# A change to a kernel

A Trainium2 kernel in raw Bass. Each change is traced through the code before it is run; then its result is given, and at the end why.

## The inputs

From the reference program:

~~~python
D_MODEL = 1024
BATCH = 1
SEQ = 256
DEPTH = 2
PLE_DIM = 256
N_MIXERS = 2
D_FF = 2816
FFN_HALF = 0.5
MLA_HEADS = 16
MLA_Q_RANK = 512
MLA_KV_RANK = 256
MLA_NOPE = 64
MLA_ROPE = 32
MLA_V = 64
ROPE_THETA = 10000.0
FOX_HEADS = 16
FOX_HEAD_DIM = 64
Q_BLOCK = 128
EPS = 1e-6
N_MLA_LAYERS = (DEPTH + N_MIXERS - 1) // N_MIXERS
N_FOX_LAYERS = DEPTH // N_MIXERS
DEPTH_2 = 1
CHUNK = 64
CONV_A_GROUPS = 8
CONV_A_GROUP_DIM = D_MODEL // 16
CONV_A_DIM = CONV_A_GROUPS * CONV_A_GROUP_DIM
CONV_A_WIDTH = 3
DN_HEADS = 4
DN_HEAD_DIM = D_MODEL // 8
DN_DIM = DN_HEADS * DN_HEAD_DIM
DN_CONV_WIDTH = 4
MIX_DIM = CONV_A_DIM + DN_DIM
IN_PROJ_DIM = 3 * CONV_A_DIM + 4 * DN_DIM + 2 * DN_HEADS
N_GROUPS = 4
EXPERTS_PER_GROUP = 8
N_EXPERTS = N_GROUPS * EXPERTS_PER_GROUP
TOP_K = 2
EXPERT_FF = D_MODEL // 2
MOE_BLOCK = 128
_drawn_inputs = setup_inputs
def setup_inputs(seed=0):
    out = dict(first_inputs(seed))
    for name, value in second_inputs(seed + 1).items():
        if name != "x":
            out[name + "_2"] = value
    return out
def setup_inputs(seed=0):
    import zlib
    import numpy as np
    out = dict(_drawn_inputs(seed))
    spreads = {}
    factors = {'dn_norm_g_2': 3.085, 'conv_a_norm_g_2': 2.703, 'ffn_norm_g_2': 2.696}
    for name, (base, spread) in spreads.items():
        noise = np.random.default_rng([zlib.crc32(name.encode()), seed]).standard_normal(out[name].shape)
        drawn = base * np.exp(spread * noise) if base else spread * noise
        out[name] = __import__('jax').numpy.asarray(drawn.astype(out[name].dtype))
    for name, factor in factors.items():
        out[name] = (out[name] * factor).astype(out[name].dtype)
    return out
~~~

## The kernel

This version passes the check below. Parts that the changes do not touch are left out, as marked.

~~~python
from contextlib import ExitStack
import numpy as np
import concourse.bass as bass
from concourse import mybir
P = 128
T = 256
D = 1024
KD = D // P
DEPTH = 2
FF = 2816
FFC = FF // P
PLE = 256
# ... lines 13 to 20 left out
CAP = 32
QUAD = P // CAP
# ... lines 23 to 124 left out
def two_block_kernel(nc, xT, pT, pos, par, weights, experts, out):
    with ExitStack() as ctx:
# ... lines 127 to 235 left out
        def turned_part(part):
            return B[2 + part][:, :].rearrange("p (m s) -> p m s", s=P)[:, :, 0:CAP]
# ... lines 238 to 245 left out
        dve_step = sem("dve_step")
# ... lines 247 to 278 left out
        rt_ready, rt_max, rt_exp, rt_gate, rt_rows, rt_diag = (
            sem("rt_ready"), sem("rt_max"), sem("rt_exp"), sem("rt_gate"), sem("rt_rows"), sem("rt_diag"))
# ... lines 281 to 356 left out
        def _(pool):
# ... lines 358 to 367 left out
            for i in range(1 - QUAD, QUAD):
                st.link(nc.gpsimd.affine_select(out=stack[:], in_=stack[:], compare_op=ALU.not_equal, fill=1.0,
                                                base=CAP * i, pattern=[[-1, P]], channel_multiplier=1))
# ... lines 371 to 391 left out
        def _(pe):
# ... lines 393 to 890 left out
            pe.wait_ge(rt_gate, 1)
# ... lines 892 to 927 left out
            def moe_gathered():
# ... lines 929 to 937 left out
                def gate_up(r, x, at):
# ... lines 939 to 941 left out
                    s0 = CAP * (x % QUAD)
                    for half in range(2):
                        for i in range(2):
                            arrived(r, at + 2 * half + i)
                        for part in range(2):
                            for k in range(4 * half, 4 * half + 4):
                                g = CAP * (k % QUAD)
                                expert_mm(B[part][g:g + CAP, :], gathered[:, k, s0:s0 + CAP],
# ... lines 950 to 958 left out
                def down(r, x, at):
                    s0 = CAP * (x % QUAD)
                    pe.wait_ge(ex_act, r * QUAD + x + 1)
                    for m in range(EC):
                        if m % 2 == 0:
                            arrived(r, at + m // 2)
                        for half in range(2):
                            expert_mm(B[4 + half][s0:s0 + CAP, :], act[:, 0, m * CAP:(m + 1) * CAP],
# ... lines 967 to 1000 left out
                last = NE // QUAD - 1
                gate_up(0, 0, 0)
                turn_parts(0, 0)
                quad(0, first=True)
                opening[0] = False
                with pe.Fori(1, last) as r:
                    quad(r)
                quad(last, last=True)
                pe.wait_ge(y_act, last + 1)
                pe.wait_ge(y_dve, last + 1)
                pe.wait_ge(slots_T_in, last + 1)
                scatter(last, 0, B[6:8])
                scatter(last, 1, B[4:6])
            def moe_dense():
                for k in range(KD):
                    for c in range(2):
                        ins = nc.tensor.transpose(OUTB[k // 2][:, (k % 2) * T + c * P:(k % 2) * T + (c + 1) * P],
                                                  h_tok[:, c, k * P:(k + 1) * P], ident[:])
                ins.then_inc(back_turned, 1)
                pe.wait_ge(back_in, 1)
                pe.wait_ge(rt_gate, 2)
                late = [0]
                opening[0] = True
                def arrived_dense(r, n):
                    place, uses = place_of(n)
                    pe.wait_ge(moe_in[place], r * 16 + 16 * uses)
                def mul(o, l, r, start, inc=None, by=1):
                    ins = nc.tensor.matmul(o, l, r, start=start, stop=True, skip_group_check=True)
                    if inc is not None:
                        ins.then_inc(inc, by)
                    elif late[0]:
                        ins.then_inc(dense_used, late[0])
                        late[0] = 0
                def expert(r, e0, n0, first=False, start=False, last=False):
                    base = r * (2 * EC) + e0 * EC
                    down0 = n0 + (0 if last else 4)
                    for i in range(0 if last else 4):
                        arrived_dense(r, n0 + i)
                    for i in range(0 if first else 2):
                        arrived_dense(r, down0 + i)
                    for m in range(EC):
                        if m == 1 and not last:
                            pe.wait_ge(rt_diag, r * 2 + (e0 + 1))
                            for c in range(2):
                                ins = nc.tensor.matmul(B[2 + e0 % 2][:, c * P:(c + 1) * P], ones[:], dense_diag[:, e0 % 2, c * P:(c + 1) * P],
                                                       start=True, stop=True, skip_group_check=True)
                                if start and c == 0:
                                    ins.then_inc(moe_free, 4)
                                if c:
                                    ins.then_inc(rt_rows, 1)
                        if not last:
                            if not first or m >= 2:
                                pe.wait_ge(act_ready, base + (m - 1))
                            for part in range(2):
                                for k in range(KD):
                                    mul(B[m % 2][:, part * T:(part + 1) * T], four_tiles(n0, 8 * k + 4 * part + m, 1),
                                        dense_x[:, k, :], k == 0 and part == 0,
                                        gu_ready if part == 1 and k == KD - 1 else None)
                        if not first:
                            pe.wait_ge(act_ready, base + (m + 1 - EC))
                            for o in range(KD):
                                end = o == KD - 1
                                mul(OUTB[o // 2][:, (o % 2) * T:(o % 2 + 1) * T], four_tiles(down0, 8 * m + o, 1),
                                    dense_act[:, m, :], start and m == 0 and o % 2 == 0,
                                    (moe_free if m == EC - 1 else dense_used) if end else None,
                                    (2 if last else 6) if m == EC - 1 else 1)
                            if m == EC - 1:
                                late[0] = 1
                expert(0, 0, 0, first=True)
                expert(0, 1, 4, start=True)
                expert(0, 2, 10)
                expert(0, 3, 16)
                opening[0] = False
                with pe.Fori(1, NE // 2 - 1) as r:
                    expert(r, 2, 10)
                    expert(r, 3, 16)
                    assert late[0]
                expert(NE // 2 - 1, 2, 10, last=True)
                late[0] = 0
                nc.tensor.transpose(B[0][:, 0:P], ident[:], ident[:]).then_inc(acc_ready, 1)
# ... lines 1081 to 1087 stand in the diff
            norm_sums("final", KD)
            assert owed[0] <= 1
        @block.scalar
        def _(act_e):
            st = Steps(act_e, act_step)
            def squares(name, src, nk, src_sem, counts):
                for i in range(nk // 2):
                    act_e.wait_ge(src_sem, counts(i))
                    nc.scalar.activation(sq[:, 2 * i:2 * i + 2, :], src[:, 2 * i:2 * i + 2, :],
                                         ACT.Square).then_inc(norm_sq, 1)
                nc.scalar.preload_act_table_set("natural_log")
            def root(name, dim):
                n = NORM[name]
                act_e.wait_ge(norm_sum, n + 1)
                st.link(nc.scalar.activation(lnv[:, n % 2, 0:T], sums_bank(name)[:, 0:T], ACT.Ln, bias=eps_col[:, 0:1],
                                             scale=1.0 / dim))
                nc.scalar.activation(rstd[:, n % 2, :], lnv[:, n % 2, 0:T], ACT.Exp, scale=-0.5).then_inc(norm_rstd, 1)
            def norm(name, src, nk, dim, src_sem, counts):
                squares(name, src, nk, src_sem, counts)
                root(name, dim)
            def updates(name):
                product = {"ffn2_0": "mla_o", "ffn2_1": "fox_o", "ffn_2": "mix_out"}.get(name)
                if product:
                    return lin_free, lambda i: LIN[product] + i + 1
                return h_ready, lambda i: H_AT[name] + i + 1
            def residual_norm(name):
                norm(name, h[:], KD, D, *updates(name))
            def pair_squares(first, ready, src):
                for j in range(2):
                    g = first + j
                    act_e.wait_ge(*ready)
                    if g >= 2:
                        act_e.wait_ge(hn_sum, g - 1)
                    nc.scalar.activation(sqh[:, g % 2, :, :].rearrange("p a t -> p (a t)"), src(j), ACT.Square).then_inc(hn_sq, 1)
            def group_roots(groups, banks, dim):
                for g, bank in zip(groups, banks):
                    act_e.wait_ge(hn_sum, g + 1)
                    st.done(nc.scalar.activation(lnv[:, g % 2, :], B[bank][:, :], ACT.Ln, bias=eps_col[:, 0:1],
                                                 scale=1.0 / dim))
                st.settled()
                for g in groups:
                    if g >= 2:
                        act_e.wait_ge(hn_done, g - 1)
                    nc.scalar.activation(rsh[:, g % 2, :], lnv[:, g % 2, :], ACT.Exp, scale=-0.5).then_inc(hn_rs, 1)
            def high_part(n, reg=0, wait=True, done=high_in):
                act_e.wait_ge(slot_in[n % RING], reg * 16 + 16 * (n // RING + 1))
                if wait:
                    act_e.wait_ge(ring_free, reg * RING + (n - 1))
                lo, hi = held_tiles(n)
                nc.scalar.activation(high_of(n)[:, lo * P:hi * P], ring[:, n % RING, lo * P:hi * P],
                                     ACT.Copy).then_inc(done, 1)
            def first_high_part(name):
                high_part(PLAN[name], wait=False, done=first_high)
            def x_high_pair(name, i):
                act_e.wait_ge(*pair_ready(name, i))
                for k in (2 * i, 2 * i + 1):
                    nc.scalar.activation(x_hi[:, k, :], h[:, k, :], ACT.Copy, scale=col("g_" + name, k)).then_inc(x_high, 1)
            def square_pair(i):
                nc.scalar.activation(h_sq[i], h[:, 2 * i:2 * i + 2, :].rearrange("p a t -> p (a t)"),
                                     ACT.Square).then_inc(norm_sq, 1)
            def pair_ready(name, i):
                if name == "ffn1_0":
                    return x_in, 16
                at, count = updates(name)
                return at, count(i)
            def ffn_inputs(name):
                nc.scalar.preload_act_table_set("natural_log")
                for i in range(KD // 2):
                    x_high_pair(name, i)
                    square_pair(i)
                high_part(PLAN[name] + 2, wait=False)
            def dense_ffn(name, follower=None):
                base = PLAN[name]
                root(name, D)
                nc.scalar.preload_act_table_set("silu_and_others")
                def silu_part(c, b, reg=0):
                    act_e.wait_ge(gate_scaled, reg + (GU[name] + c + 1))
                    nc.scalar.activation(expg[:, b, :], gate_r[:, b, :], ACT.Silu).then_inc(sig_ready, 1)
                silu_part(0, 0)
                for j in range(RING):
# ... lines 1168 to 1428 left out
                    nc.scalar.preload_act_table_set("silu_and_others")
                    high_part(mix + 6)
                if i == 2:
                    high_part(mix + 7)
                if i == 3:
                    conv_silu(3, 2)
                    nc.scalar.preload_act_table_set("natural_log")
                    high_part(mix + 8)
                if i == 5:
                    high_part(mix + 9)
                    pair_squares(HN["conv_a"], (hn_src, 1), lambda j: flat_pair(y_a, 2 * j))
                if i == 6:
                    group_roots([HN["conv_a"], HN["conv_a"] + 1], [4, 5], 64)
            nc.scalar.preload_act_table_set("silu_and_others")
            act_e.wait_ge(lin_free, L + 14)
            nc.scalar.activation(z_gate, z_gate, ACT.Silu).then_inc(silu_e, 1)
            nc.scalar.preload_act_table_set("natural_log")
            for c in range(2):
                g = HN["dn_o"] + c
                act_e.wait_ge(hn_src, 2 + c)
                act_e.wait_ge(hn_sum, g - 1)
                nc.scalar.activation(sqh[:, g % 2, :, :].rearrange("p a t -> p (a t)").rearrange("p (n t) -> p n t", t=P),
                                     convt[:, :, c * P:(c + 1) * P], ACT.Square).then_inc(hn_sq, 1)
                group_roots([g], [3 - c], 128)
                if c == 0:
                    nc.scalar.preload_act_table_set("natural_log")
            nc.scalar.preload_act_table_set("natural_log_exp_and_others")
            for i in range(KD // 2):
                act_e.wait_ge(*pair_ready("ffn_2", i))
                for k in (2 * i, 2 * i + 1):
                    nc.scalar.activation(hn[:, k, :], h[:, k, :], ACT.Copy, scale=col("g_ffn_2", k)).then_inc(norm_out, 1)
                square_pair(i)
            act_e.wait_ge(norm_sum, NORM["ffn_2"] + 1)
            st.link(nc.scalar.activation(lnv[:, 1, 0:2], B[7][:, 0:2], ACT.Ln, bias=eps_col[:, 0:1], scale=1.0 / D))
            nc.scalar.activation(mix_r, lnv[:, 1, 0:2], ACT.Exp, scale=-0.5).then_inc(norm_rstd, 1)
            act_e.wait_ge(mix_sharp, 3)
            def gate_exps(i):
                act_e.wait_ge(rt_max, i + 1)
                c0, n, d0 = ((40, 4, 44), (200, 1, 201))[i]
                for c in range(2):
                    ins = nc.scalar.activation(route[:, c, d0:d0 + n], route[:, c, c0:c0 + n], ACT.Exp, scale=mix_r[:, c:c + 1])
                ins.then_inc(rt_exp, 1)
            gate_exps(0)
            act_e.wait_ge(turn_h, 1)
            for half in range(2):
                for c in range(2):
                    ins = nc.scalar.activation(h_tok[:, c, 512 * half:512 * (half + 1)], turned_tokens(c, half)[:, :], ACT.Copy,
                                               scale=mix_r[:, c:c + 1])
            ins.then_inc(h_tok_in, 1)
            gate_exps(1)
            def moe_gathered():
                def gathered_half(r):
                    act_e.wait_ge(gather_sum, r * 2 + 2)
                    nc.scalar.activation(gathered[:, 4:8, :].rearrange("p k s -> p (k s)"), B[7][:, :],
                                         ACT.Copy).then_inc(gather_act, 1)
                def gate_part(r, x):
                    act_e.wait_ge(ex_gu, r * QUAD + x + 1)
                    nc.scalar.activation(partial[:, 0, :], B[0][:, :], ACT.Copy).then_inc(part_in[0], 1)
                def gate_silu(r, x):
                    act_e.wait_ge(ex_turned, r * QUAD + x + 1)
                    nc.scalar.activation(expg[:, 0, 0:P].rearrange("p (m s) -> p m s", s=CAP), turned_part(0),
                                         ACT.Silu).then_inc(ex_silu, 1)
                def quad(r, last=False):
                    for e in range(QUAD):
                        done = last and e == QUAD - 1
                        if not done:
                            gate_part(r, e + 1)
                        if e == 2 and not last:
                            gathered_half(r + 1)
                        if e == QUAD - 1:
                            act_e.wait_ge(ex_down, r + 1)
                            nc.scalar.activation(y_slots[:, 512:1024], B[5][:, :], ACT.Copy).then_inc(y_act, 1)
                        if not done:
                            gate_silu(r, e + 1)
                gathered_half(0)
                gate_part(0, 0)
                gate_silu(0, 0)
                with act_e.Fori(0, NE // QUAD - 1) as r:
                    quad(r)
                quad(NE // QUAD - 1, last=True)
# ... lines 1509 to 1515 stand in the diff
                    for j in range(2):
                        act_e.wait_ge(gu_ready, r * 2 + (GU["moe"] + j + 1))
                        nc.scalar.activation(expg[:, j, :], B[j][:, 0:T], ACT.Silu).then_inc(sig_ready, 1)
            residual_norm("final")
        @block.vector
        def _(dve):
            st = Steps(dve, dve_step)
            V = nc.vector
            def norm_apply(name, src, nk, gain, dst):
                n = NORM[name]
                dve.wait_ge(norm_rstd, n + 1)
                for k in range(nk):
                    ins = V.scalar_tensor_tensor(out=dst[:, k, :], in0=src[:, k, :], scalar=col(gain, k),
                                                 in1=rstd[:, n % 2, :], op0=ALU.mult, op1=ALU.mult)
                    ins.then_inc(norm_out, 1)
            def add_residual(bank, i, scale, inc):
                hh = h[:, 2 * i:2 * i + 2, :].rearrange("p a t -> p (a t)")
                ins = V.scalar_tensor_tensor(out=hh, in0=bank[:, :], scalar=scale, in1=hh, op0=ALU.mult, op1=ALU.add)
                if inc is not None:
                    ins.then_inc(inc, 1)
                return ins
            def low_tiles(n, lo, hi):
                cols = slice(lo * P, hi * P)
                return V.tensor_tensor(ring_lo[:, n % RING, cols], ring[:, n % RING, cols],
                                       high_of(n)[:, cols].bitcast(F32), ALU.subtract)
            def low_part(name, c, reg=0, between=None):
                n = PLAN[name] + c
                dve.wait_ge(high_in, reg * RING + (SPLIT_AT[name] + c))
                lo, hi = held_tiles(n)
                if between:
                    low_tiles(n, lo, 18)
                    between()
                    lo = 18
                low_tiles(n, lo, hi).then_inc(low_in, 1)
            def first_low_part(name):
                dve.wait_ge(first_high, FIRST[name] + 1)
                low_tiles(PLAN[name], *held_tiles(PLAN[name])).then_inc(first_low, 1)
            def silu_times_up(b, wait_sig, at, reg, gate_row, to, used=None):
                dve.wait_ge(sig_ready, wait_sig)
                V.tensor_tensor(gate_r[:, b, :], B[b][:, T:2 * T], expg[:, b, :], ALU.mult).then_inc(glu_step, 1)
                dve.wait_ge(glu_step, reg + (at + 1))
                if used is not None:
                    dve.wait_ge(dense_used, used)
                V.tensor_tensor(to, gate_r[:, b, :], gate_row, ALU.mult).then_inc(act_ready, 1)
            def x_low_pair(name, i):
                for k in (2 * i, 2 * i + 1):
                    dve.wait_ge(x_high, X_AT[name] + k + 1)
                    V.scalar_tensor_tensor(out=x_lo[:, k, :], in0=h[:, k, :], scalar=col("g_" + name, k),
                                           in1=x_hi[:, k, :].bitcast(F32), op0=ALU.mult,
                                           op1=ALU.subtract).then_inc(x_low, 1)
            def add_square(name, i):
                dve.wait_ge(norm_sq, SQ_AT[name] + i + 1)
                ins = V.tensor_tensor(h_sq[0], h_sq[0], h_sq[i], ALU.add)
                if i == KD // 2 - 1:
                    ins.then_inc(norm_part, 1)
                else:
                    st.link(ins)
            def add_squares(name):
                for i in range(1, KD // 2):
                    add_square(name, i)
            def dense_ffn(name, follower=None, product=None):
                f, gu0 = FFNS.index(name), GU[name]
                n = NORM[name]
                if name == "ffn1_0":
                    low_part(name, 1)
                    low_part(name, 2)
                def halves(bank):
                    return bank[:, :].rearrange("p (a t) -> p t a", a=2)
                def scaled_gate(c, b, reg=0):
                    dve.wait_ge(gu_ready, reg + (gu0 + c + 1))
                    V.tensor_reduce(gate_r[:, b, :], halves(GATE[b]), AXX, ALU.add).then_inc(gate_sum, 1)
                    dve.wait_ge(gate_sum, reg + (gu0 + c + 1))
                    V.tensor_tensor(gate_r[:, b, :], gate_r[:, b, :], rstd[:, n % 2, :], ALU.mult).then_inc(gate_scaled, 1)
                def act_part(c, b, reg=0):
                    i = gu0 + c
                    V.tensor_reduce(act[:, b, :], halves(UP[b]), AXX, ALU.add).then_inc(glu_step, 1)
                    dve.wait_ge(glu_step, reg * 4 + (4 * i + 1))
                    V.tensor_tensor(act[:, b, :], act[:, b, :], rstd[:, n % 2, :], ALU.mult).then_inc(glu_step, 1)
                    dve.wait_ge(sig_ready, reg + (i + 1))
                    dve.wait_ge(glu_step, reg * 4 + (4 * i + 2))
# ... lines 1596 to 2131 left out
            V.tensor_tensor(R(320, 32), R(128, 32), R(160, 32), ALU.add).then_inc(rt_gate, 1)
# ... lines 2133 to 2136 left out
            dve.wait_ge(rt_gate, 1)
            st.link(V.tensor_tensor(R(0, 32), B[3][:, 0:2 * NE].rearrange("p (c e) -> p c e", e=NE), R(320, 32), ALU.mult))
            st.link(V.tensor_scalar(R(0, 32), R(0, 32), -1.0, CAP + 1.0, ALU.mult, ALU.add))
            def of_expert(lo, c, r):
                quad = route[:, c, bass.ds(r * QUAD + lo, QUAD)]
                return quad.rearrange("p (e a) -> p e a", a=1).to_broadcast([P, QUAD, CAP])
            def of_quad(t, c):
                return t[:, c, :].rearrange("p (e s) -> p e s", s=CAP)
            def take_slots(r):
                for c in range(2):
                    ins = V.tensor_tensor(of_quad(slots, c), rep(col("first_wins", 0, CAP), QUAD), of_expert(0, c, r),
                                          ALU.is_equal)
                ins.then_inc(slots_in, 1)
            take_slots(0)
            dve.wait_ge(rt_exp, 2)
            st.link(V.tensor_reduce(R(202, 1), R(44, 4), AXX, ALU.add))
            st.link(V.tensor_scalar_add(R(203, 1), R(201, 1), 1.0))
            st.link(V.tensor_tensor(R(202, 1), R(202, 1), R(203, 1), ALU.mult))
            st.link(V.reciprocal(R(204, 1), R(202, 1)))
            st.link(V.tensor_tensor(R(205, 1), R(204, 1), R(201, 1), ALU.mult))
            st.done(V.tensor_tensor(R(64, 32), R(128, 32), wide(204, 32), ALU.mult))
            st.link(V.tensor_tensor(R(96, 32), R(160, 32), wide(205, 32), ALU.mult))
            V.tensor_tensor(R(288, 32), R(64, 32), R(96, 32), ALU.add).then_inc(rt_gate, 1)
            def moe_gathered():
                def gathered_half(r):
                    dve.wait_ge(gather_sum, r * 2 + 1)
                    V.tensor_copy(gathered[:, 0:4, :].rearrange("p k s -> p (k s)"), B[6][:, :]).then_inc(gather_dve, 1)
                def gate_slots(r):
                    dve.wait_ge(slots_in, r * 2 + 1)
                    for c in range(2):
                        ins = V.tensor_tensor(of_quad(gated_slots, c), of_quad(slots, c), of_expert(288, c, r), ALU.mult)
                    ins.then_inc(slots_in, 1)
                    dve.wait_ge(slots_in, r * 2 + 2)
                def slots_back(r):
                    dve.wait_ge(slots_turned, r + 1)
                    V.tensor_copy(slots_T, B[6][:, 0:T]).then_inc(slots_T_in, 1)
                def up_part(r, x):
                    dve.wait_ge(ex_gu, r * QUAD + x + 1)
                    V.tensor_copy(partial[:, 1, :], B[1][:, :]).then_inc(part_in[1], 1)
                def silu_up(r, x):
                    s3_, a3 = (v.rearrange("p (m s) -> p m s", s=CAP) for v in (expg[:, 0, 0:P], act[:, 0, 0:P]))
                    dve.wait_ge(ex_silu, r * QUAD + x + 1)
                    V.tensor_tensor(a3, turned_part(1), s3_, ALU.mult).then_inc(ex_act, 1)
                def quad(r, first=False, last=False):
                    for e in range(QUAD):
                        done = last and e == QUAD - 1
                        if not done:
                            up_part(r, e + 1)
                        if e == 2 and not last:
                            gathered_half(r + 1)
                        if e == QUAD - 1:
                            dve.wait_ge(ex_down, r + 1)
                            V.tensor_copy(y_slots[:, 0:512], B[4][:, :]).then_inc(y_dve, 1)
                        if not done:
                            silu_up(r, e + 1)
                        if not first and e < 2:
                            dve.wait_ge(ex_scatter, r * 2 + (e - 1))
                            for i in range(2):
                                add_residual(B[6 + i], 2 * e + i, 1.0, ex_added if i == 1 else None)
                        if e == 0:
                            gate_slots(r)
                            if not last:
                                take_slots(r + 1)
                        if e == QUAD - (2 if last else 1):
                            slots_back(r)
                gathered_half(0)
                dve.wait_ge(rt_gate, 2)
                up_part(0, 0)
                silu_up(0, 0)
                last = NE // QUAD - 1
                quad(0, first=True)
                with dve.Fori(1, last) as r:
                    quad(r)
                quad(last, last=True)
                for half in range(2):
                    dve.wait_ge(ex_scatter, 2 * last + half + 1)
                    for i in range(2):
                        add_residual(B[(6, 4)[half] + i], 2 * half + i, 1.0, h_ready)
            def moe_dense():
                dve.wait_ge(back_turned, 1)
# ... lines 2217 to 2222 stand in the diff
                        ins = V.tensor_tensor(dense_diag[:, x, c * P:(c + 1) * P], ident[:],
                                              route[:, c, bass.ds(r * 2 + (288 + x), 1)].to_broadcast([P, P]), ALU.mult)
                    ins.then_inc(rt_diag, 1)
                    dve.wait_ge(rt_rows, r * 2 + (x + 1))
                    for j in range(EC):
                        silu_times_up(j % 2, reg + (GU["moe"] + x * EC + j + 1), 4 * GU["moe"] + x * EC + j, reg,
                                      B[2 + x][:, 0:T], dense_act[:, j, :],
                                      None if first else reg + (x * EC + j + 1 - EC))
                expert(0, 0, first=True)
                expert(0, 1)
                with dve.Fori(1, NE // 2) as r:
                    expert(r, 0)
                    expert(r, 1)
                dve.wait_ge(acc_ready, 4 * len(FFNS) + 1)
# ... lines 2237 to 2243 stand in the diff
            norm_apply("final", h, KD, "g_final", hn)
def _tiles(w):
    k, m = w.shape
    return w.reshape(k // P, P, m // P, P).transpose(2, 0, 1, 3).reshape(-1, P, P)
def _chunks(tiles):
    n = len(tiles)
    c = chunks_of(n)
    if c * CT > n:
        tiles = np.concatenate([tiles, np.zeros((c * CT - n, P, P), tiles.dtype)])
    return np.ascontiguousarray(tiles.reshape(c, CT, P, P).transpose(0, 2, 1, 3)).reshape(c, P, CT * P)
def _gated(w_gate, w_up, w_down, n):
    gate, up = _tiles(w_gate).reshape(n, KD, P, P), _tiles(w_up).reshape(n, KD, P, P)
    down = w_down.reshape(n, P, KD, P).transpose(0, 2, 1, 3)
    none = np.zeros((1, KD, P, P), gate.dtype)
    parts = [np.concatenate([gate, none]), np.concatenate([up, none]), np.concatenate([none, down])]
    return _chunks(np.concatenate(parts, axis=1).reshape(-1, P, P))
def _wide(w):
    k = w.shape[0]
    return w.reshape(k // P, P, 2, 4, P).transpose(2, 0, 3, 1, 4).reshape(-1, P, P)
def kernel(**inputs):
    import concourse.bacc as bacc
    from concourse.bass_utils import run_bass_kernel_spmd
    a = {k: np.asarray(v) for k, v in inputs.items()}
    def ffn(which, layer):
        w = a[f"{which}_w_in"][layer]
        return _gated(w[:, :FF], w[:, FF:], a[f"{which}_w_out"][layer], FFC)
    def ple(layer):
        gate = _tiles(a["ple_w_gate"][layer]).reshape(KD, KD, P, P)
        proj = _tiles(a["ple_w_proj"][layer]).reshape(KD, 2, P, P)
        return _chunks(np.concatenate([gate, proj], axis=1).reshape(-1, P, P))
    w = a["mla_w_in"][0]
    latents = np.zeros((9, P, D), w.dtype)
    latents[:KD, :, :QR + KVR + ROPE] = w.reshape(KD, P, -1)
    mla_in = latents.reshape(3, 3, P, D).transpose(0, 2, 1, 3).reshape(3, P, CT * P)
    def by_slices(w, slices, per):
        k, m = w.shape
        w = w.reshape(k // P, P, slices // per, per, m // slices).transpose(2, 1, 3, 0, 4).reshape(slices // per, P, -1)
        none = np.zeros((slices // per, P, CT * P - w.shape[2]), w.dtype)
        return np.ascontiguousarray(np.concatenate([w, none], axis=2))
    mla_q = by_slices(a["mla_w_uq"][0], 4, 2)
    ukv = a["mla_w_ukv"][0].reshape(KVR, H, NOPE + DV)
    mla_k, mla_v = (by_slices(ukv[:, :, lo:lo + 64].reshape(KVR, -1), 2, 2) for lo in (0, NOPE))
    fox = a["fox_w_in"][0]
    w2 = a["w_in_2"][0]
    order = [4, 3, 5, 2, 0, 1, 6]
    mix_in = np.concatenate([w2[:, 512 * i:512 * (i + 1)] for i in order], axis=1)
    def rows_of(w):
        e, k, m = w.shape
        return w.reshape(e, k // P, P, m // P, P).transpose(0, 1, 3, 2, 4)
    gate_up = np.concatenate([rows_of(a["w_gate_2"][0]), rows_of(a["w_up_2"][0])], axis=2).reshape(NE, 4, MCT, P, P)
    down = rows_of(a["w_down_2"][0]).reshape(NE, 2, MCT, P, P)
    parts = [gate_up[0]]
    for e in range(NE):
        parts += [gate_up[e + 1]] if e + 1 < NE else []
        parts += [down[e]]
    experts = np.ascontiguousarray(np.concatenate(parts).transpose(0, 2, 1, 3)).reshape(MOE_CHUNKS, P, MCT * P)
    weights = np.concatenate([
        ffn("ffn1", 0), mla_in, mla_k, mla_q, mla_v, _chunks(_tiles(a["mla_w_o"][0])), ffn("ffn2", 0), ple(0),
        ffn("ffn1", 1), _chunks(np.concatenate([_wide(fox[:, lo:lo + D]) for lo in (0, D, 2 * D)])),
        _chunks(_tiles(a["fox_w_o"][0])), ffn("ffn2", 1), ple(1),
        _chunks(_tiles(mix_in)),
        _chunks(_tiles(a["w_out_2"][0]).reshape(KD, 2, 4, P, P).transpose(1, 0, 2, 3, 4).reshape(-1, P, P))])
    assert weights.shape[0] == N_CHUNKS
    def cols(v):
        return v.reshape(-1, P).T
    def nope(v):
        return np.concatenate([v[:NOPE], np.ones(P - NOPE, v.dtype)])[:, None]
    def rows(v):
        return np.broadcast_to(v[None, :], (P, len(v)))
    def packed(v):
        return v.reshape(KD, P, -1).transpose(1, 0, 2).reshape(P, -1)
    even_odd = [*range(0, H, 2), *range(1, H, 2)]
    f32 = np.float32
    half = ROPE // 2
    inv = (f32(10000.0) ** (-np.arange(0, ROPE, 2, dtype=f32) / f32(ROPE))).astype(f32)
    values = {
        "g_q_lat": cols(a["mla_g_q_lat"][0]), "g_kv_lat": cols(a["mla_g_kv_lat"][0]),
        "mla_qn": nope(a["mla_g_qn"][0]), "mla_kn": nope(a["mla_g_kn"][0]),
        "rope_q": rows(a["mla_g_qn"][0][NOPE:]), "rope_k": rows(a["mla_g_kn"][0][NOPE:]),
        "fox_qn": np.concatenate([a["fox_g_qn"][0]] * 2)[:, None],
# ... lines 2324 to 2355 left out
~~~

## The check

Each version is built for the chip and then run in the instruction-level simulator with its race detector on. The run must end, and the outputs must be finite and agree with the reference within bounds. A version can fail by a data race, a semaphore race, a deadlock, NaN or inf, wrong values, a read of memory that it has not written, or a refusal by the build. The simulator fills memory that was never written with NaN and refuses most reads of bytes that still belong to an earlier tile. The race detector takes semaphore waits and drains, with what follows from them, as order. Queue order serves between TensorE's matmuls and transposes, except in the row-tile case below; on another engine it does not order a compute instruction's write after an earlier compute instruction's read, whatever the distance. It also counts as data races, when nothing orders them, two engines on one PSUM bank and 32-partition quadrant, reads included; two matmuls from different row tiles of one tiling mode into one bank and quadrant; and two Pool instructions in which different Q7 cores both read or both write the same 16 partitions, the cores being counted from each operand's start partition. A wait on an engine's compute instruction covers its earlier compute instructions. Most reads of SBUF or PSUM bytes last written under another tensor's name are refused, padding included.

## Change 1, to the kernel above

~~~diff
--- before.py
+++ after.py
@@ -1081,7 +1081,7 @@
             assert owed[0] == 0
             pe.wait_ge(peak_in, 1)
             most = pe.value_load(peak[0:1, 0:1])
-            with pe.If(most < CAP + 1):
+            with pe.If(most < 1):
                 moe_gathered()
             with pe.Else():
                 moe_dense()
@@ -1509,7 +1509,7 @@
             nc.scalar.preload_act_table_set("silu_and_others")
             act_e.wait_ge(peak_in, 1)
             most = act_e.value_load(peak[0:1, 0:1])
-            with act_e.If(most < CAP + 1):
+            with act_e.If(most < 1):
                 moe_gathered()
             with act_e.Else():
                 with act_e.Fori(0, NE * EC // 2) as r:
@@ -2217,6 +2217,7 @@
                 for i in range(4):
                     ins = V.tensor_copy(dense_x[:, 2 * i:2 * i + 2, :].rearrange("p a t -> p (a t)"), OUTB[i][:, :])
                 ins.then_inc(back_in, 1)
+                dve.wait_ge(rt_gate, 2)
                 def expert(r, x, first=False):
                     reg = r * (2 * EC)
                     for c in range(2):
@@ -2237,7 +2238,7 @@
                 for i in range(4):
                     add_residual(OUTB[i], i, 1.0, h_ready)
             most = dve.value_load(peak[0:1, 0:1])
-            with dve.If(most < CAP + 1):
+            with dve.If(most < 1):
                 moe_gathered()
             with dve.Else():
                 moe_dense()
~~~

### Trace

1. The diff, hunk by hunk.
   - PE: the `If` on `most` becomes `most < 1`; this chooses between `moe_gathered` and `moe_dense`.
   - ACT: the same condition; the else arm is the `Fori` over `gu_ready`, `B[0:2]`, `expg` and `sig_ready`.
   - DVE `moe_dense`: adds `dve.wait_ge(rt_gate, 2)` after `back_in`.
   - DVE: the same condition as PE.

2. Which arm runs? With 256 tokens and TOP_K 2, 512 choices fall on 32 experts, so the peak is at least 16. `CAP + 1` is 33, which agrees with `most` being a count. `most < 1` is then false on all three engines, so they choose the dense arm together. Any branch on another queue would stand in lines left out; the printed expert stream order is common to both arms.

3. Can the added wait hang? The DVE increments `rt_gate` at `R(320, 32)` and again at `R(288, 32)`, both before the branch. The second depends on `rt_exp` 2, which ACT gives before its own branch. The wait is met. It also orders the write of columns 288 onward before `route[:, c, bass.ds(r * 2 + (288 + x), 1)]` reads them, which the DVE queue alone would not do: the Trainium skill's Vector page says DRAIN does not make a same-engine read-after-write safe. The `dense_x` copies stand ahead of the wait but read only `OUTB` after `back_turned`.

4. Are the opening transposes ordered? PE writes `OUTB` from `h_tok`, DVE copies it and increments `back_in`, and PE waits for it before accumulating. PE's wait for `h_tok_in` is not printed, nor is the bank choice of `turned_tokens`; both stay open. `B[3]`, read by the DVE for the ranks, is rewritten only after PE's `rt_gate` 2, so that one closes.

5. Gate and up buffers. For global chunk n PE waits `act_ready >= n - 1` from n = 2. At n = 2 the value is 1, chunk 0 done. At n = 4, `base + (m - 1)` is 3, chunks 0 to 2 done. At n = 127 it is 126, chunk 125 done. That frees `B[n % 2]` and, through `gu_ready` and `sig_ready`, also `expg[:, n % 2]` and `gate_r[:, n % 2]`. ACT reads the bank first; DVE reads its upper half after `sig_ready`, so the two do not share the bank at once.

6. Counts. ACT makes 64 trips of two, 128 chunks; DVE makes 32 experts of four. `glu_step` uses `4 * GU["moe"] + x * EC + j`: earlier FFNs give four steps per chunk, this arm one. The waited value is one above it, right for the first product.

7. Can `dense_act` be overwritten too early, or deadlock? Expert q chunk j waits `dense_used >= 4q + j - 3`. Expert 1 chunk 0 waits 1, given by the down product at m = 0. Expert 1 chunk 3 waits 4. The fourth count rides on the next plain `mul` because m = 3 uses `moe_free`. That next `mul` needs only `act_ready` 7, chunks 0 to 6, so chunk 7 can proceed. For expert 31 chunk 3 the need is 124; the last call waits `act_ready` 125 and its first `mul` gives it. No cycle.

8. Rows. PE waits `rt_diag` q + 1 at m == 1, after m = 0 is issued; DVE increments it before waiting `rt_rows` q + 1. `dense_diag` and `B[2 + x]` return after two experts, past `rt_rows` and `act_ready`. At q = 31 both reach 32.

9. Weights. The stream is gate/up 0 at 0..3, gate/up 1 at 4..7, down 0 at 8..9, then 10..13 and 14..15. The calls use n0 0, 4, 10 and 16. The last call, r = 15, reads 10 + 180 = 190 and 191, the end of 192. `moe_free` receives 4 + 31 * 6 + 2 = 192. The bodies of `place_of` and the loader are left out.

10. PSUM bits. Each gate/up bank starts only at part 0, k 0; part 1 finds clear bits and overwrites. `OUTB` starts only in `expert(0, 1, start=True)` for even o; odd o overwrites, then all add. This agrees with the PSUM page's first idiom. The last products complete before the transpose carrying `acc_ready`, and `add_residual` waits for it with four `h_ready` increments, as in the other arm.

11. Values: the dense arm weights every expert by its gate, zero where unchosen, so it computes the same sum. No printed fault remains. The riskiest new access is the DVE read of route columns 288 onward, closed by the added `rt_gate` wait. The open risk is PE's unseen `h_tok` wait. The forecast is a pass.

Verdict before the run: it passes the check (chance of passing: 77 in 100).

### Result

The version passed the check.

## Why change 1 passed

A near version failed with a data race:

~~~text
RaceCondition: Single-core race (core 0)
READ(sb_sqh) without proper synchronization with prior op WRITE(sb_sqh) which is DVE instruction #1478, but this READ is only synchronized with DVE instructions through #1477.
Prior Instruction I-9344 : DVE TensorTensor wait:S[dve_step]>=289 out=[dt.float32@sb_sqh_set+288:[[1024, 128], [352, 2], [1, 32]]] in=[dt.float32@sb_sqh_set+64:[[1024, 128], [352, 2], [1, 32]], dt.float32@sb_sqh_set+96:[[1024, 128], [352, 2], [1, 32]]] op=AluOpType.add  update:S[rt_gate]++1
[cut]
~~~

From that version to this one:

~~~diff
--- before.py
+++ after.py
@@ -2218,4 +2218,5 @@
                     ins = V.tensor_copy(dense_x[:, 2 * i:2 * i + 2, :].rearrange("p a t -> p (a t)"), OUTB[i][:, :])
                 ins.then_inc(back_in, 1)
+                dve.wait_ge(rt_gate, 2)
                 def expert(r, x, first=False):
                     reg = r * (2 * EC)
~~~

With `most < 1` false for a peak of at least 16 (512 choices over 32 experts), every engine takes the dense arm. After the `dense_x` copies, its DVE work reads `route[:, c, bass.ds(r * 2 + (288 + x), 1)]`. Those columns are the gates written last before the branch, by `V.tensor_tensor(R(288, 32), ...).then_inc(rt_gate, 1)`. That instruction is not wrapped in `st.link`, so no wait covers it before the branch; in this version the wait on `rt_gate` 2 does.

The near version lacks `dve.wait_ge(rt_gate, 2)` in `moe_dense`. Its message names the write I-9344, `out=[dt.float32@sb_sqh_set+288...`, `update:S[rt_gate]++1`, and says that the READ is synchronized only through DVE #1477 while the write is #1478. The printed part of the message does not name the reader. The one line that differs is a DVE wait, and the DVE instruction after it that reads these columns is the `dense_diag` product. The wait on `back_turned` does not help: the PE's own `rt_gate` 2 wait stands after its wait for `back_in`.

The rule comes from the check and its message, which do not take DVE queue order as order here. The Vector page says the same of consecutive instructions: "The DRAIN does not make a same-engine read-after-write safe." It also says that one intervening DVE op removed the stale read it measured, and the `dense_x` copies stand between here, so that measurement does not show a stale read on the chip in this case. The gathered arm is protected by its own `dve.wait_ge(rt_gate, 2)` before `up_part(0, 0)` and `gate_slots`.

The new wait cannot hang. It needs `rt_exp` 2, which ACT gives in `gate_exps(1)` before branching. No chip run is shown.

The trace in hindsight. The forecast was right. Step 3 decided it: it named the write to columns 288 onward, the read in the dense arm and the added wait that joins them, the same write that the near message prints. Recounted: chunk 127 waits `act_ready` 126; the last call waits 125 and its first `mul` gives `dense_used` 124; `moe_free` totals 4 + 31 * 6 + 2 = 192. Step 4 left open the PE's order after the `h_tok` write and the bank choice of `turned_tokens`; step 9 left open `place_of` and the loader. The pass settles these for the simulator only. Step 6's four `glu_step` counts per earlier chunk, and step 11's zero gates where unchosen, rested partly on left-out lines.

To carry over. When a changed condition sends a kernel into its other arm, check that each value produced just before the branch and read in this arm is covered by a wait or an explicit drain, before the branch or in this arm, even on the same Vector queue; the wait may stand only in the arm that used to run.
